# A change to a kernel

A Trainium2 kernel in Tile for eight cores. Each change is traced through the code before it is run; then its result is given, and at the end why.

## The inputs

From the reference program:

~~~python
D_MODEL = 1024
BATCH = 1
SEQ = 1024
DEPTH = 1
GRID_W = 64
HG_HEADS = 4
HG_DK = 128
HG_DV = 128
HG_W = HG_HEADS * HG_DK
HG_CHUNK = 64
AT_HEADS = 8
AT_KV_HEADS = 2
AT_GROUP = AT_HEADS // AT_KV_HEADS
AT_HD = 64
AT_W = AT_HEADS * AT_HD
AT_KV_W = AT_KV_HEADS * AT_HD
Q_BLOCK = 128
ROPE_THETA = 10000.0
ROPE_AXIS_DIM = AT_HD // 2
D_FF = 2816
CONV_W = 3
EPS = 1e-6
IN_SIZES = (HG_W, HG_W, HG_W, HG_W, HG_W,
            AT_W, AT_KV_W, AT_KV_W,
            D_MODEL, D_MODEL)
D_IN = int(sum(IN_SIZES))
IN_SPLITS = tuple(int(v) for v in np.cumsum(IN_SIZES)[:-1])
kernel_name = "hybrid_hgrn2_gqa2drope_convffn_encoder"
_first_inputs = setup_float32
_narrow_inputs = setup_float32
~~~

The reference program's inputs, by name, type and shape, before any split over the cores:

~~~text
x: bfloat16 [1, 1024, 1024]
norm1_g: bfloat16 [1, 1024]
w_in: bfloat16 [1, 1024, 5376]
hg_lb_fwd: bfloat16 [2, 512]
hg_lb_bwd: bfloat16 [2, 512]
hg_onorm_g: bfloat16 [1, 128]
q_norm_g: bfloat16 [1, 64]
k_norm_g: bfloat16 [1, 64]
w_branch_a: bfloat16 [1, 512, 1024]
w_branch_b: bfloat16 [1, 512, 1024]
w_out: bfloat16 [1, 1024, 1024]
norm2_g: bfloat16 [1, 1024]
w_up: bfloat16 [1, 1024, 5632]
conv_w: bfloat16 [1, 3, 5632]
conv_b: bfloat16 [1, 5632]
w_down: bfloat16 [1, 2816, 1024]
~~~

## The kernel

This version passes the check below.

~~~python
from contextlib import ExitStack
from itertools import cycle
import ml_dtypes
import numpy as np
import concourse.bass as bass
from concourse import mybir
from concourse.replica_groups import get_cc_xor_peer_info
BF = mybir.dt.bfloat16
FH = mybir.dt.float16
F32 = mybir.dt.float32
U8 = mybir.dt.uint8
AF = mybir.ActivationFunctionType
OP = mybir.AluOpType
AX = mybir.AxisListType
EPS = 1e-6
GROUPS = [list(range(8))]
def input_shard_spec():
    return {}
def _tables():
    bf = ml_dtypes.bfloat16
    eye = np.eye(128, dtype=np.float32)
    perm = np.stack([eye, eye[::-1]]).astype(bf)
    pos = np.arange(1024)
    inv = 10000.0 ** (-np.arange(0, 32, 2, dtype=np.float32) / 32.0)
    trig = []
    for d in range(2):
        t = pos if d == 0 else 1023 - pos
        cols = []
        for p in (t // 64, t % 64):
            ang = p.astype(np.float32)[:, None] * inv[None, :]
            cols.append((np.cos(ang), np.sin(ang)))
        cos, sin = (np.concatenate([cols[0][j], cols[1][j]], axis=1) for j in range(2))
        cs = np.stack([cos, sin], axis=1)
        trig.append(cs.reshape(8, 128, 64).transpose(1, 0, 2).reshape(128, 512))
    trig = np.stack(trig).astype(np.float16)
    hm = np.ones((8, 130), np.float32)
    hm[0, 0] = 0
    hm[7, 129] = 0
    core = np.concatenate([hm, (np.arange(8) % 2)[:, None].astype(np.float32)], axis=1).astype(bf)
    p = np.arange(128)
    amask = ((p[:, None] <= p[None, :]) & (p[:, None] // 64 == p[None, :] // 64)).astype(np.uint8)
    return perm, trig, core, amask
def kernel(tc, ins, outs):
    nc = tc.nc
    out = outs[0]
    pid = nc.partition_id()
    dirv = pid % 2
    head = pid // 2
    kvh = pid // 4
    perm_np, trig_np, core_np, amask_np = _tables()
    perm_d = nc.inline_tensor(perm_np, "c_perm")
    trig_d = nc.inline_tensor(trig_np, "c_trig")
    core_d = nc.inline_tensor(core_np, "c_core")
    amask_d = nc.inline_tensor(amask_np, "c_amask")
    x = ins["x"][0]
    w_in = ins["w_in"][0]
    w_up = ins["w_up"][0]
    w_down = ins["w_down"][0]
    V, S, G, T, Y = nc.vector, nc.scalar, nc.gpsimd, nc.tensor, nc.sync
    with ExitStack() as es:
        P = es.enter_context(tc.sbuf_pool(name="P", bufs=1))
        W = es.enter_context(tc.sbuf_pool(name="W", bufs=10))
        PS = es.enter_context(tc.psum_pool(name="PS", bufs=1))
        NB = {"s1": 2, "s2": 2, "pv": 1, "b1": 2, "gx": 1}
        def bank(shape, name="pb", tag="b1"):
            return PS.tile(shape, F32, name=name, tag=tag, bufs=NB[tag])
        esA = ExitStack()
        A = esA.enter_context(tc.sbuf_pool(name="A", bufs=1))
        esX = ExitStack()
        X = esX.enter_context(tc.sbuf_pool(name="X", bufs=1))
        perm = P.tile([128, 128], BF, name="perm")
        ident = P.tile([128, 128], BF, name="ident")
        G.dma_start(out=perm[:], in_=perm_d[bass.ds(dirv, 1), :, :].rearrange("a p f -> p (a f)"))
        nident = P.tile([128, 128], BF, name="nident")
        xall = X.tile([128, 8, 1024], BF, name="xall")
        xt = [xall[:, i, :] for i in range(8)]
        mypos = (dirv * (15 - 2 * pid) + pid) % 8
        win = X.tile([128, 8, 576], BF, name="win")
        def xload(i):
            Y.dma_start(out=xt[i][:], in_=x[bass.ds((dirv * (7 - 2 * i) + i) * 128, 128), :])
        def wcols(dst0, off, n):
            Y.dma_start(out=win[:, :, dst0:dst0 + n],
                        in_=w_in[:, bass.ds(off, n)].rearrange("(k p) c -> p k c", p=128))
        for i in range(4):
            xload(i)
        wcols(0, 1024 + dirv * 512 + head * 128, 128)
        wcols(256, 2560 + pid * 64, 64)
        wcols(320, 3072 + kvh * 64, 64)
        wcols(384, 512 + head * 128, 128)
        wcols(512, 3200 + kvh * 64, 64)
        xload(4)
        xload(5)
        xh = X.tile([2, 1024], BF, name="xh")
        Y.dma_start(out=xh[0:1, :], in_=x[bass.ds((pid * 128 + 1023) % 1024, 1), :])
        Y.dma_start(out=xh[1:2, :], in_=x[bass.ds((pid * 128 + 128) % 1024, 1), :])
        wcols(128, head * 128, 128)
        xload(6)
        xload(7)
        vrow = P.tile([128, 3, 128], BF, name="vrow")
        V.memset(vrow[0:32, 0, :], 0.0)
        epsc = P.tile([128, 1], F32, name="epsc")
        V.memset(epsc[:], EPS)
        S.preload_act_table_set("natural_log_exp_and_others")
        S.dma_start(out=vrow[0:8, 0, :], in_=ins["norm1_g"][0].rearrange("(r f) -> r f", f=128))
        S.dma_start(out=ident[:], in_=perm_d[0])
        G.dma_start(out=vrow[16:18, 0, :], in_=ins["hg_lb_fwd"][:, bass.ds(head * 128, 128)])
        G.dma_start(out=vrow[18:20, 0, :], in_=ins["hg_lb_bwd"][:, bass.ds(head * 128, 128)])
        G.dma_start(out=vrow[20:21, 0, :], in_=ins["hg_onorm_g"][:, :])
        G.dma_start(out=vrow[8:16, 0, :], in_=ins["norm2_g"][0].rearrange("(r f) -> r f", f=128))
        gqk = P.tile([128, 2, 64], BF, name="gqk")
        G.dma_start(out=gqk[:, 0, :], in_=ins["q_norm_g"][0:1, :].to_broadcast([128, 64]))
        G.dma_start(out=gqk[:, 1, :], in_=ins["k_norm_g"][0:1, :].to_broadcast([128, 64]))
        trig = A.tile([128, 8, 2, 32], FH, name="trig")
        G.dma_start(out=trig[:], in_=trig_d[bass.ds(dirv, 1), :, :].rearrange("a p (t c d) -> p (a t) c d", t=8, c=2))
        corec = P.tile([128, 131], BF, name="corec")
        G.dma_start(out=corec[:], in_=core_d[bass.ds(pid, 1), :].to_broadcast([128, 131]))
        amask = P.tile([128, 128], U8, name="amask")
        G.dma_start(out=amask[:], in_=amask_d[:, :])
        G.dma_start(out=vrow[0:44, 1, :], in_=ins["conv_w"][0, 0].rearrange("(r f) -> r f", f=128))
        G.dma_start(out=vrow[44:88, 1, :], in_=ins["conv_w"][0, 1].rearrange("(r f) -> r f", f=128))
        G.dma_start(out=vrow[0:44, 2, :], in_=ins["conv_w"][0, 2].rearrange("(r f) -> r f", f=128))
        G.dma_start(out=vrow[44:88, 2, :], in_=ins["conv_b"][0].rearrange("(r f) -> r f", f=128))
        def wtile():
            return W.tile([128, 4096], BF, name="wt", tag="wt")
        gp = []
        for i in range(5):
            t = wtile()
            tv = t[:].rearrange("p (k c) -> p k c", k=8)
            c0 = (2048, 4352, 4864, 3328, 3840)[i]
            Y.dma_start(out=tv, in_=w_in[:, c0:c0 + 512].rearrange("(k p) c -> p k c", p=128))
            gp.append(tv)
        wa = wtile()[:].rearrange("p (k c) -> p k c", k=4)
        Y.dma_start(out=wa, in_=ins["w_branch_a"][0].rearrange("(k p) c -> p k c", p=128))
        wb = wtile()[:].rearrange("p (k c) -> p k c", k=4)
        Y.dma_start(out=wb, in_=ins["w_branch_b"][0].rearrange("(k p) c -> p k c", p=128))
        wo = []
        for o in range(2):
            t = wtile()[:].rearrange("p (k c) -> p k c", k=4)
            Y.dma_start(out=t, in_=ins["w_out"][0][o * 512:(o + 1) * 512, :].rearrange("(k p) c -> p k c", p=128))
            wo.append(t)
        wu, wd = [None] * 11, [None] * 6
        def load_up(i, t, mid=None):
            t = t.rearrange("p (k g c) -> p k g c", k=8, g=2)
            for g in range(2):
                if g and mid:
                    mid()
                c0 = g * 2816 + i * 256
                Y.dma_start(out=t[:, :, g, :], in_=w_up[:, c0:c0 + 256].rearrange("(k p) c -> p k c", p=128))
            wu[i] = t
        def load_down(i, t):
            n = 4 if i < 5 else 2
            t = t.rearrange("p (k c) -> p k c", k=4)
            Y.dma_start(out=t[:, 0:n], in_=w_down[i * 512:i * 512 + n * 128, :].rearrange("(k p) c -> p k c", p=128))
            wd[i] = t
        ffn_order = []
        for i in range(6):
            ffn_order += [(load_up, 2 * i)] + ([(load_up, 2 * i + 1)] if i < 5 else []) + [(load_down, i)]
        onesm = P.tile([128, 128], BF, name="onesm")
        G.memset(onesm[:], 1.0 / 1024)
        onesh = P.tile([128, 128], BF, name="onesh")
        G.memset(onesh[:], 1.0 / 128)
        rmask = A.tile([128, 1024], BF, name="rmask")
        G.memset(rmask[:], 1.0)
        G.memset(rmask[:].rearrange("p (n c) -> p n c", c=64)[:, :, 0:1], 0.0)
        def rsqrt(dst, src, scale=1.0):
            S.activation(dst, src, AF.Ln, scale=scale, bias=epsc[:])
            S.activation(dst, dst, AF.Exp, scale=-0.5)
        uT = P.tile([128, 8, 1024], FH, name="uT", tag="uT")
        stat = A.tile([128, 16], F32, name="stat")
        permr = A.tile([128, 8, 128], FH, name="permr")
        vec = P.tile([128, 24], F32, name="vec")
        g1c, g2c, onc = vec[:, 0:8], vec[:, 8:16], vec[:, 20:21]
        corf = P.tile([128, 131], F32, name="corf")
        hmask, dflag = corf[:, 0:130], corf[:, 130:131]
        lbd = P.tile([128, 8], F32, name="lbd")
        lb, omlb, nomlb = lbd[:, 4:5], lbd[:, 5:6], lbd[:, 6:7]
        sg = A.tile([128, 1024], F32, name="sg", tag="sg")
        qh = A.tile([128, 1024], BF, name="qh")
        tok = A.tile([128, 8, 384], FH, name="tok")
        G.memset(tok[:, :, 320:384], 1.0)
        def sq_act(i):
            jk = A.tile([128, 1024], BF, name="jka", tag="ep")
            S.activation(jk[:], xt[i][:], AF.Square, scale=1.0 / 32, accum_out=stat[:, i:i + 1])
        def sq_dve(i):
            jk = A.tile([128, 1024], BF, name="jkv", tag="en")
            V.scalar_tensor_tensor(out=jk[:], in0=xt[i][:], scalar=1.0 / 1024, in1=xt[i][:],
                                   op0=OP.mult, op1=OP.mult, accum_out=stat[:, i:i + 1])
        def rs(p):
            i = p * 2
            rsqrt(stat[:, 8 + i:10 + i], stat[:, i:i + 2])
            for ii in (i, i + 1):
                V.tensor_scalar(out=permr[:, ii, :], in0=perm[:], scalar1=stat[:, 8 + ii:9 + ii], scalar2=None, op0=OP.mult)
        def tr(p, mid=None):
            for k2 in range(4):
                pt = bank([128, 2, 256], "tps", "s1" if k2 % 2 else "s2")
                for kk_ in range(2):
                    k = k2 * 2 + kk_
                    for q in range(2):
                        T.matmul(pt[:, kk_, q * 128:(q + 1) * 128], lhsT=xt[p * 2 + q][:, k * 128:(k + 1) * 128],
                                 rhs=permr[:, p * 2 + q, :], start=True, stop=True)
                for kk_ in range(2):
                    k = k2 * 2 + kk_
                    dst = uT[:, k, p * 256:(p + 1) * 256]
                    if k2 % 2 == 0:
                        S.activation(dst, pt[:, kk_, :], AF.Copy, scale=g1c[:, k:k + 1])
                    else:
                        V.tensor_scalar(out=dst, in0=pt[:, kk_, :], scalar1=g1c[:, k:k + 1], scalar2=None, op0=OP.mult)
                if k2 == 1 and mid:
                    mid()
        def tokproj(i):
            pp = bank([128, 320], "pp")
            for k in range(8):
                T.matmul(pp[:], lhsT=uT[:, k, i * 128:(i + 1) * 128], rhs=win[:, k, 256:576], start=(k == 0), stop=(k == 7))
            S.activation(tok[:, i, 0:320], pp[:], AF.Copy)
        def projp(pf, p, w0):
            for k in range(8):
                T.matmul(pf[:, (p % 2) * 256:(p % 2 + 1) * 256], lhsT=win[:, k, w0:w0 + 128], rhs=uT[:, k, p * 256:(p + 1) * 256],
                         start=(k == 0), stop=(k == 7))
        def sigmoid_exp(dst, src, tmp, scale=-1.0):
            S.activation(tmp, src, AF.Exp, scale=scale)
            S.activation(tmp, tmp, AF.Ln, bias=1.0)
            S.activation(dst, tmp, AF.Exp, scale=-1.0)
        gl = A.tile([128, 1024], F32, name="gl")
        xT = P.tile([128, 8, 130], BF, name="xT")
        uO = P.tile([128, 8, 130], FH, name="uO")
        ro = X.tile([128, 130], FH, name="ro")
        rsd = X.tile([128, 3], F32, name="rsd")
        rdiag = X.tile([128, 130], FH, name="rdiag")
        ones1 = X.tile([128, 128], FH, name="ones1")
        G.memset(ones1[:], 1.0)
        def own_rs():
            for j, pos in enumerate((mypos, (mypos + 7 + 2 * dirv) % 8, (mypos + 9 - 2 * dirv) % 8)):
                G.tensor_copy(out=rsd[:, j:j + 1], in_=stat[:, bass.ds(pos + 8, 1)])
            for j, c0, n, i0 in ((0, 1, 128, 0), (1, 0, 1, 127), (2, 129, 1, 0)):
                G.tensor_scalar(out=rdiag[:, c0:c0 + n], in0=ident[:, i0:i0 + n], scalar1=rsd[:, j:j + 1], scalar2=None, op0=OP.mult)
        cvec = P.tile([128, 176], F32, name="cvec")
        cwc = [cvec[:, 0:44], cvec[:, 44:88], cvec[:, 88:132]]
        cbc = cvec[:, 132:176]
        def own_tr(q):
            pt = bank([128, 4, 128], "xtp", "s2" if q else "s1")
            for j in range(4):
                k = q * 4 + j
                T.matmul(pt[:, j, :], lhsT=xall[:, bass.ds(mypos, 1), k * 128:(k + 1) * 128].rearrange("p a f -> p (a f)"), rhs=ident[:], start=True, stop=True)
            S.activation(xT[:, q * 4:q * 4 + 4, 1:129], pt[:], AF.Copy)
        def own_halo():
            pt = bank([128, 8, 2], "xhp", "b1")
            for k in range(8):
                T.matmul(pt[:, k, :], lhsT=xh[0:2, k * 128:(k + 1) * 128], rhs=ident[0:2, 0:2], start=True, stop=True)
            S.activation(xT[:, :, 0:130:129], pt[:], AF.Copy)
        cg = A.tile([128, 8, 2, 64], FH, name="cg")
        sgn = A.tile([128, 8, 2, 64], FH, name="sgn")
        ngqk = A.tile([128, 2, 64], BF, name="ngqk")
        G.tensor_scalar(out=ngqk[:], in0=gqk[:], scalar1=-1.0, scalar2=None, op0=OP.mult)
        for ax in range(2):
            for hh in range(2):
                d0 = ax * 32 + hh * 16
                s0 = ax * 32 + (1 - hh) * 16
                for dst, cs, g in ((cg, 0, gqk[:, :, d0:d0 + 16]), (sgn, 1, (gqk if hh else ngqk)[:, :, s0:s0 + 16])):
                    G.tensor_tensor(out=dst[:, :, :, d0:d0 + 16],
                                    in0=trig[:, :, cs:cs + 1, ax * 16:ax * 16 + 16].to_broadcast([128, 8, 2, 16]),
                                    in1=g.unsqueeze(1).to_broadcast([128, 8, 2, 16]), op=OP.mult)
        G.tensor_scalar(out=nident[:], in0=ident[:], scalar1=-1.0, scalar2=None, op0=OP.mult)
        qT = A.tile([128, 1024], FH, name="qT")
        kT = A.tile([128, 1024], FH, name="kT")
        G.memset(qT[64:128, :], 0.0)
        G.memset(kT[64:128, :], 0.0)
        G.memset(kT[64:65, :], 1.0)
        qk_t = {}
        def qk_sum(hf):
            qk = tok[:, hf * 4:hf * 4 + 4, 0:128]
            qsq = A.tile([128, 4, 128], BF, name="qsq", tag="qsq", bufs=1)
            V.tensor_tensor(out=qsq[:], in0=qk, in1=qk, op=OP.mult)
            qms = A.tile([128, 8], F32, name="qms", tag="qms", bufs=2)
            V.tensor_reduce(out=qms[:], in_=qsq[:].rearrange("p t (c d) -> p (t c) d", d=64), axis=AX.X, op=OP.add)
            qk_t[hf] = qms
        def qk_rms(hf):
            rsqrt(qk_t[hf][:], qk_t[hf][:], 1.0 / 64)
        def qk_rope(hf):
            ts = slice(hf * 4, hf * 4 + 4)
            qk = tok[:, ts, 0:128]
            qm2 = qk_t[hf][:].rearrange("p (t c) -> p t c", c=2)
            qn = A.tile([128, 4, 128], FH, name="qn", tag="qn", bufs=2)
            V.tensor_tensor(out=qn[:].rearrange("p t (c d) -> p t c d", d=64),
                            in0=qk.rearrange("p t (c d) -> p t c d", d=64),
                            in1=qm2.unsqueeze(3).to_broadcast([128, 4, 2, 64]), op=OP.mult)
            r1 = A.tile([128, 4, 128], FH, name="r1", tag="r1", bufs=1)
            V.tensor_tensor(out=r1[:], in0=qn[:], in1=cg[:, ts].rearrange("p t c d -> p t (c d)"), op=OP.mult)
            r2 = A.tile([128, 4, 128], FH, name="r2", tag="qsq", bufs=1)
            qn5 = qn[:].rearrange("p t (x h d) -> p (t x) h d", h=2, d=16)
            r25 = r2[:].rearrange("p t (x h d) -> p (t x) h d", h=2, d=16)
            sg5 = sgn[:, ts].rearrange("p t c (x h d) -> p (t c x) h d", h=2, d=16)
            for hh in range(2):
                V.tensor_tensor(out=r25[:, :, hh, :], in0=qn5[:, :, 1 - hh, :], in1=sg5[:, :, hh, :], op=OP.mult)
            qr = A.tile([128, 4, 128], FH, name="qr", tag="qn", bufs=2)
            V.tensor_tensor(out=qr[:], in0=r1[:], in1=r2[:], op=OP.add)
            qk_t[hf] = qr
        def qk_tr(hf):
            pt = bank([128, 512], "qkp", "s2")
            for j in range(4):
                T.matmul(pt[:, j * 128:(j + 1) * 128], lhsT=qk_t[hf][:, j, :], rhs=ident[:], start=True, stop=True)
            S.activation(kT[0:64, hf * 512:(hf + 1) * 512], pt[64:128, :], AF.Copy)
            S.activation(qT[0:64, hf * 512:(hf + 1) * 512], pt[0:64, :], AF.Copy, scale=0.125)
        kk = A.tile([128, 1024], BF, name="kk")
        bc = A.tile([128, 1024], F32, name="bc")
        b3 = bc[:].rearrange("p (n c) -> p n c", c=64)
        al = A.tile([128, 16], F32, name="al")
        kd = A.tile([128, 1024], BF, name="kd")
        qd = A.tile([128, 1024], BF, name="qd")
        graw = P.tile([128, 4, 130], BF, name="graw")
        gexg = P.tile([128, 8, 130], F32, name="gexg")
        gsig = P.tile([128, 20, 130], FH, name="gsig")
        og = P.tile([128, 4, 130], BF, name="og")
        nmx = A.tile([128, 2, 8], F32, name="nmx")
        kd2 = A.tile([128, 1024], BF, name="kd2")
        def smax(i, hf):
            ps = bank([128, 512], "smax", "s1")
            T.matmul(ps[:], lhsT=qT[:, i * 128:(i + 1) * 128],
                     rhs=kT[:, hf * 512:(hf + 1) * 512], start=True, stop=True)
            V.tensor_reduce(out=nmx[:, hf, i:i + 1], in_=ps[:], axis=AX.X, op=OP.max)
        def gate_units():
            n = 0
            for i in range(5):
                for c2 in range(2):
                    pg = bank([128, 2, 130], "pg", ("s2", "s2", "gx", "s1", "pv", "s1", "b1", "b1", "s2", "s2")[n])
                    for j in range(2):
                        c = c2 * 2 + j
                        for k in range(8):
                            T.matmul(pg[:, j, :], lhsT=gp[i][:, k, c * 128:(c + 1) * 128], rhs=uO[:, k, :],
                                     start=(k == 0), stop=(k == 7))
                        if j == 0:
                            yield
                    g0 = (0, 12, 16, 4, 8)[i] + c2 * 2
                    if g0 < 4:
                        S.activation(graw[:, g0:g0 + 2, :], pg[:], AF.Copy)
                    S.activation(gex(g0, g0 + 2), pg[:], AF.Exp, scale=-1.0)
                    n += 1
                    yield
        units = gate_units()
        gexp = []
        def gex(g0, g1):
            if 4 <= g0 < 12:
                return gexg[:, g0 - 4:g1 - 4, :]
            if g0 < 4:
                return gexg[:, g0:g1, :]
            return gexp[0][:, g0 - 12:g1 - 12, :]
        def gate_ln(g0, g1):
            S.activation(gex(g0, g1), gex(g0, g1), AF.Ln, bias=1.0)
        def gate_exp(g0, g1):
            S.activation(gsig[:, g0:g1, :], gex(g0, g1), AF.Exp, scale=-1.0)
        def fill(n=1):
            for _ in range(n):
                next(units, None)
        with tc.manual_schedule(engines={mybir.EngineType.Activation, mybir.EngineType.DVE, mybir.EngineType.PE}):
            vps = bank([128, 8], "vps", "gx")
            sq_act(0)
            V.scalar_tensor_tensor(out=qh[:, 0:512], in0=xt[1][:, 0:512], scalar=1.0 / 1024, in1=xt[1][:, 0:512],
                                   op0=OP.mult, op1=OP.mult, accum_out=stat[:, 1:2])
            sth = A.tile([128, 1], F32, name="sth")
            S.activation(qh[:, 512:1024], xt[1][:, 512:1024], AF.Square, scale=1.0 / 32, accum_out=sth[:])
            V.tensor_tensor(out=stat[:, 1:2], in0=stat[:, 1:2], in1=sth[:], op=OP.add)
            rs(0)
            sq_act(2)
            T.matmul(vps[:, 0:8], lhsT=vrow[0:8, 0, :], rhs=ident[0:8, 0:8], start=True, stop=True)
            V.tensor_copy(out=vec[:, 0:8], in_=vps[:])
            sq_dve(3)
            tr(0, lambda: rs(1))
            tr(1)
            f0 = bank([128, 512], "pf", "pv")
            projp(f0, 0, 0)
            projp(f0, 1, 0)
            def f_sig(hf):
                sl = slice(hf * 512, (hf + 1) * 512)
                S.activation(gl[:, sl], gl[:, sl], AF.Ln, bias=1.0)
                S.activation(sg[:, sl], gl[:, sl], AF.Exp, scale=-1.0)
                G.tensor_scalar(out=kk[:, sl], in0=sg[:, sl], scalar1=nomlb, scalar2=omlb, op0=OP.mult, op1=OP.add)
            def f_ln(hf):
                sl = slice(hf * 512, (hf + 1) * 512)
                S.activation(gl[:, sl], sg[:, sl], AF.Ln, scale=omlb, bias=lb)
            def f_scan(hf):
                sl = slice(hf * 512, (hf + 1) * 512)
                V.tensor_tensor_scan(out=bc[:, sl], data0=rmask[:, sl], data1=gl[:, sl], initial=0.0, op0=OP.mult, op1=OP.add)
                G.tensor_tensor(out=bm[:, hf * 8:hf * 8 + 8, :], in0=b3[:, hf * 8:hf * 8 + 8, :],
                                in1=b3[:, hf * 8:hf * 8 + 8, 31:32].to_broadcast([128, 8, 64]), op=OP.subtract)
            def f_exp(hf):
                sl = slice(hf * 512, (hf + 1) * 512)
                S.activation(en[:, sl], bmf[:, sl], AF.Exp, scale=-1.0)
                G.tensor_tensor(out=kd[:, sl], in0=kk[:, sl], in1=en[:, sl], op=OP.mult)
            def q_sig(hf, pq):
                sl = slice(hf * 512, (hf + 1) * 512)
                sq_ = A.tile([128, 512], F32, name="sq_", tag="sq_")
                sigmoid_exp(sq_[:], pq[:], sq_[:])
                if hf:
                    S.activation(qh[:, sl], pq[:], AF.Copy)
                    G.tensor_tensor(out=qh[:, sl], in0=qh[:, sl], in1=sq_[:], op=OP.mult)
                else:
                    V.tensor_tensor(out=qh[:, sl], in0=pq[:], in1=sq_[:], op=OP.mult)
            def q_exp(hf):
                sl = slice(hf * 512, (hf + 1) * 512)
                S.activation(ep[:, sl], bmf[:, sl], AF.Exp)
                G.tensor_tensor(out=qd[:, sl], in0=qh[:, sl], in1=ep[:, sl], op=OP.mult)
            bm = gl[:].rearrange("p (n c) -> p n c", c=64)
            bmf = gl[:]
            sq_act(4)
            tokproj(0)
            sq_dve(5)
            rs(2)
            tokproj(1)
            vps = bank([128, 32], "vpsb", "gx")
            T.matmul(vps[:, 0:32], lhsT=vrow[0:32, 0, :], rhs=ident[0:32, 0:32], start=True, stop=True)
            V.tensor_copy(out=vec[:, 8:24], in_=vps[:, 8:24])
            V.tensor_copy(out=corf[:], in_=corec[:])
            V.tensor_sub(out=lbd[:, 0:1], in0=vec[:, 16:17], in1=vec[:, 17:18])
            V.tensor_sub(out=lbd[:, 1:2], in0=vec[:, 18:19], in1=vec[:, 19:20])
            V.tensor_sub(out=lbd[:, 2:3], in0=lbd[:, 1:2], in1=lbd[:, 0:1])
            V.scalar_tensor_tensor(out=lbd[:, 4:5], in0=lbd[:, 2:3], scalar=dflag, in1=lbd[:, 0:1], op0=OP.mult, op1=OP.add)
            V.tensor_scalar(out=lbd[:, 5:6], in0=lbd[:, 4:5], scalar1=-1.0, scalar2=None, op0=OP.mult)
            tokproj(2)
            S.activation(gl[:, 0:512], f0[:], AF.Exp, scale=-1.0)
            sigmoid_exp(lbd[:, 4:6], lbd[:, 4:6], lbd[:, 0:2])
            def x67():
                sq_act(6)
                sq_dve(7)
                rs(3)
            tr(2, x67)
            tokproj(3)
            V.tensor_scalar(out=lbd[:, 6:7], in0=lbd[:, 5:6], scalar1=-1.0, scalar2=None, op0=OP.mult)
            ep = A.tile([128, 1024], BF, name="ep", tag="ep")
            en = A.tile([128, 1024], BF, name="en", tag="en")
            q0 = bank([128, 512], "pf", "gx")
            f1 = bank([128, 512], "pf", "pv")
            projp(q0, 0, 128)
            projp(q0, 1, 128)
            f_sig(0)
            tr(3)
            projp(f1, 2, 0)
            qk_sum(0)
            own_rs()
            own_tr(0)
            own_tr(1)
            own_halo()
            qk_rms(0)
            G.tensor_tensor(out=uO[:], in0=xT[:], in1=g1c.unsqueeze(2).to_broadcast([128, 8, 130]), op=OP.mult)
            tokproj(4)
            qk_rope(0)
            q_sig(0, q0)
            ps = bank([128, 130], "rpso", "s1")
            T.matmul(ps[:], lhsT=ones1[:], rhs=rdiag[:], start=True, stop=True)
            tokproj(5)
            S.activation(ro[:], ps[:], AF.Copy)
            tokproj(6)
            f_ln(0)
            tokproj(7)
            V.tensor_tensor(out=uO[:], in0=uO[:], in1=ro[:].unsqueeze(1).to_broadcast([128, 8, 130]), op=OP.mult)
            qk_tr(0)
            f_scan(0)
            projp(f1, 3, 0)
            qk_sum(1)
            qk_rms(1)
            f_exp(0)
            qk_rope(1)
            S.activation(gl[:, 512:1024], f1[:], AF.Exp, scale=-1.0)
            q1 = bank([128, 512], "pf", "gx")
            projp(q1, 2, 128)
            projp(q1, 3, 128)
            smax(0, 0)
            smax(1, 0)
            fill(1)
            qk_tr(1)
            f_sig(1)
            q_exp(0)
            f_ln(1)
            smax(2, 0)
            smax(3, 0)
            vps = bank([128, 176], "vps2", "b1")
            T.matmul(vps[:, 0:88], lhsT=vrow[0:88, 1, :], rhs=ident[0:88, 0:88], start=True, stop=True)
            T.matmul(vps[:, 88:176], lhsT=vrow[0:88, 2, :], rhs=ident[0:88, 0:88], start=True, stop=True)
            S.activation(cvec[:], vps[:], AF.Copy)
        esX.close()
        PT = esA.enter_context(tc.sbuf_pool(name="PT", bufs=1))
        gexp.append(PT.tile([128, 8, 130], F32, name="gexp"))
        nmb = PT.tile([128, 8], FH, name="nmb")
        aT = PT.tile([64, 1026], BF, name="aT")
        G.memset(aT[:, 0:1026:1025], 0.0)
        rden = PT.tile([64, 1024], F32, name="rden")
        def maxrow(hq):
            ts = slice(hq * 4, hq * 4 + 4)
            V.tensor_tensor(out=nmb[:, ts], in0=nmx[:, 0, ts], in1=nmx[:, 1, ts], op=OP.max)
        def putmax(hq):
            pm = bank([128, 512], "pm", "s2")
            for j in range(4):
                i = hq * 4 + j
                T.matmul(pm[64:65, j * 128:(j + 1) * 128], lhsT=nmb[:, i:i + 1], rhs=nident[:], start=True, stop=True)
            S.activation(qT[64:65, hq * 512:(hq + 1) * 512], pm[64:65, :], AF.Copy)
        last_exp = []
        def sexp(hq, kt):
            ps = bank([128, 512], "sexp", "s2")
            T.matmul(ps[:], lhsT=kT[:, kt * 128:(kt + 1) * 128], rhs=qT[:, hq * 512:(hq + 1) * 512], start=True, stop=True)
            pe = PT.tile([128, 512], FH, name="pe", tag="pe", bufs=6)
            last_exp[:] = [S.activation(pe[:], ps[:], AF.Exp)]
            return pe
        def pvmm(pv, kt, pe):
            T.matmul(pv[:], lhsT=tok[:, kt, 256:384], rhs=pe[:], start=(kt == 0), stop=(kt == 7))
        def attdiv(hq, pv):
            sl = slice(hq * 512, (hq + 1) * 512)
            S.activation(rden[:, sl], pv[64:128, :], AF.Ln)
            S.activation(rden[:, sl], rden[:, sl], AF.Exp, scale=-1.0)
            V.tensor_tensor(out=aT[:, 1 + hq * 512:1 + (hq + 1) * 512], in0=pv[0:64, :], in1=rden[:, sl], op=OP.mult)
        kdT = PT.tile([128, 8, 128], BF, name="kdT")
        asb = PT.tile([128, 8, 128], BF, name="asb")
        tn = PT.tile([128, 16, 128], BF, name="tn")
        oT = PT.tile([128, 1026], BF, name="oT")
        G.memset(asb[:], 0.0)
        G.memset(oT[:, 0:1026:1025], 0.0)
        def kdt(q):
            pt = bank([128, 4, 128], "kdp")
            n = 3 if q else 4
            for j in range(n):
                i = q * 4 + j
                T.matmul(pt[:, j, :], lhsT=kd2[:, i * 128:(i + 1) * 128], rhs=ident[:], start=True, stop=True)
            if q:
                T.matmul(pt[0:64, 3, :], lhsT=kd2[:, 896:960], rhs=ident[:], start=True, stop=True)
                S.activation(kdT[0:64, 7, :], pt[0:64, 3, :], AF.Copy)
            S.activation(kdT[:, q * 4:q * 4 + n, :], pt[:, 0:n, :], AF.Copy)
        def intra(q):
            pa = bank([128, 4, 128], "pa", "s1")
            pas.append(pa)
            for j in range(4):
                sl = slice((q * 4 + j) * 128, (q * 4 + j + 1) * 128)
                T.matmul(pa[:, j, :], lhsT=kd[:, sl], rhs=qd[:, sl], start=True, stop=True)
        def amsk(q):
            V.copy_predicated(out=asb[:, q * 4:q * 4 + 4, :], mask=amask[:].unsqueeze(1).to_broadcast([128, 4, 128]), data=pas[q][:])
        pu, pas = {}, []
        def umm(q):
            for o in range(2):
                pu[q, o] = bank([128, 4, 128], "pu%d" % o, "s1" if q else "b1")
            for j in range(8):
                n = q * 8 + j
                if n < 15:
                    hp = (n % 2) * 64
                    T.matmul(pu[q, n % 2][:, j // 2, :], lhsT=kdT[hp:hp + 64, n // 2, :], rhs=tok[hp:hp + 64, n // 2, 128:256],
                             start=True, stop=True)
        def state(n):
            src = pu[n // 8, n % 2][:, (n % 8) // 2, :]
            if n == 0:
                V.tensor_copy(out=tn[:, 1, :], in_=src)
            else:
                V.scalar_tensor_tensor(out=tn[:, n + 1, :], in0=tn[:, n, :], scalar=al[:, n:n + 1], in1=src,
                                       op0=OP.mult, op1=OP.add)
        def omm(hf):
            po = bank([128, 512], "po", "s1" if hf else "b1")
            for j in range(4):
                i = hf * 4 + j
                T.matmul(po[:, j * 128:(j + 1) * 128], lhsT=tok[:, i, 128:256], rhs=asb[:, i, :],
                         start=(j == 0), stop=False, skip_group_check=True)
            for j in range(8):
                n = hf * 8 + j
                if n:
                    T.matmul(po[:, j * 64:(j + 1) * 64], lhsT=tn[:, n, :], rhs=qd[:, n * 64:(n + 1) * 64],
                             start=False, stop=(j == 7), skip_group_check=True)
            if hf:
                V.tensor_copy(out=oT[:, 1 + hf * 512:1 + (hf + 1) * 512], in_=po[:])
            else:
                S.activation(oT[:, 1 + hf * 512:1 + (hf + 1) * 512], po[:], AF.Copy)
        snd = P.tile([128, 8, 130], BF, name="snd")
        recv = P.tile([128, 8, 130], BF, name="recv")
        sndb = P.tile([64, 8, 130], BF, name="sndb")
        recvb = P.tile([64, 8, 130], BF, name="recvb")
        def put(sn, src, i, eng):
            slot = dirv * (7 - 2 * i) + i
            eng.tensor_copy(out=sn[:, bass.ds(slot, 1), :], in_=src[:, i * 128:i * 128 + 130].unsqueeze(1))
        with tc.manual_schedule(engines={mybir.EngineType.PE, mybir.EngineType.DVE}):
            smax(0, 1)
            fill(1)
            smax(1, 1)
            fill(1)
            smax(2, 1)
            fill(1)
            smax(3, 1)
            maxrow(0)
            f_scan(1)
            q_sig(1, q1)
            smax(4, 0)
            fill(1)
            putmax(0)
            smax(4, 1)
            fill(1)
            pv = bank([128, 512], "pv0", "pv")
            pes = []
            for kt in range(8):
                pes.append(sexp(0, kt))
                if kt == 0:
                    G.tensor_tensor(out=al[:, 0:15].unsqueeze(2), in0=bm[:, 0:15, 63:64], in1=b3[:, 1:16, 31:32], op=OP.add)
                    with tc.issue_after(last_exp[0].ins):
                        S.activation(al[:, 0:15], al[:, 0:15], AF.Exp)
                        f_exp(1)
                    kd2v, kdv = (t[:, 0:960].rearrange("p (n c) -> p n c", c=64) for t in (kd2, kd))
                    for n0, n1 in ((0, 8), (8, 15)):
                        G.tensor_tensor(out=kd2v[:, n0:n1, :], in0=kdv[:, n0:n1, :],
                                        in1=al[:, n0:n1].unsqueeze(2).to_broadcast([128, n1 - n0, 64]), op=OP.mult)
                if kt < 6:
                    smax(5 + kt // 2, kt % 2)
                if kt == 2:
                    with tc.issue_after(last_exp[0].ins):
                        q_exp(1)
                if kt in (3, 5):
                    kdt(kt // 4)
                if kt:
                    pvmm(pv, kt - 1, pes[kt - 1])
                if kt == 6:
                    maxrow(1)
                    putmax(1)
                if kt == 6:
                    intra(0)
                    intra(1)
                    amsk(0)
                    amsk(1)
                if kt == 7:
                    umm(0)
                    for n in range(8):
                        state(n)
            pv0, pv = pv, bank([128, 512], "pv1", "gx")
            pes0, pes = pes, []
            for kt in range(8):
                pes.append(sexp(1, kt))
                if kt == 0:
                    pvmm(pv0, 7, pes0[7])
                    attdiv(0, pv0)
                if kt in (1, 2):
                    fill(1)
                if kt >= 2:
                    pvmm(pv, kt - 2, pes[kt - 2])
                if kt == 3:
                    umm(1)
                    for n in range(8, 15):
                        state(n)
                if kt == 5:
                    omm(0)
                    for i in range(3):
                        put(snd, oT, i, G)
                    for i in range(3):
                        put(sndb, aT, i, G)
                if kt in (5, 6):
                    fill(1)
                if kt in (3, 5):
                    with tc.issue_after(last_exp[0].ins):
                        (gate_ln if kt == 3 else gate_exp)(0, 4)
            V.scalar_tensor_tensor(out=og[:], in0=graw[:], scalar=onc, in1=gsig[:, 0:4, :], op0=OP.mult, op1=OP.mult)
            pvmm(pv, 6, pes[6])
            omm(1)
            pvmm(pv, 7, pes[7])
            for i in range(3, 8):
                put(snd, oT, i, V)
            with tc.issue_after(last_exp[0].ins), tc.manual_schedule(engines={mybir.EngineType.Activation}):
                attdiv(1, pv)
                fill(2)
                gate_ln(12, 20)
                fill(2)
                gate_exp(12, 20)
                fill(5)
            for i in range(3, 8):
                put(sndb, aT, i, V)
        with tc.collective(replica_groups=GROUPS, shared_outs=[recv[:], recvb[:]], sems=2) as cc:
            incs = [cc.remote_dma_broadcast_einops(rc[:], sn[:], remote_sem=sem, rearrange="R p S f -> S p R f")
                    for sn, rc, sem in ((snd, recv, cc.sems[0]), (sndb, recvb, cc.sems[1]))]
            for rc, sem, inc in zip((recv, recvb), cc.sems, incs):
                cc.wait_inc(sem, inc, acquire=[rc[:]])
        esA.close()
        ut2 = P.tile([128, 2, 4096], BF, name="ut2", tag="uT")
        W2 = es.enter_context(tc.sbuf_pool(name="W2", bufs=5))
        gate_dma = P.tile([64, 8], BF, name="gate_dma")
        with tc.manual_schedule(engines={mybir.EngineType.SP}):
            def gate_load():
                Y.dma_start(out=gate_dma[:], in_=sndb[:, :, 0])
            for i, (ld, a) in enumerate(ffn_order):
                if i == 5:
                    gate_load()
                if i < 2:
                    ld(a, ut2[:, i, :])
                elif 8 <= i < 13:
                    ld(a, W2.tile([128, 4096], BF, name="wt2", tag="wt2")[:])
                else:
                    ld(a, wtile()[:])
        B = es.enter_context(tc.sbuf_pool(name="B", bufs=1))
        with tc.manual_schedule(engines={mybir.EngineType.Activation, mybir.EngineType.DVE, mybir.EngineType.PE}):
            oh = B.tile([128, 4, 130], BF, name="oh")
            rv = recv[:].rearrange("p (h d) f -> p h d f", d=2)
            V.tensor_tensor(out=oh[:], in0=rv[:, :, 0, 0:130], in1=rv[:, :, 1, 129::-1], op=OP.add)
            osq = B.tile([128, 4, 130], BF, name="osq")
            V.tensor_tensor(out=osq[:], in0=oh[:], in1=oh[:], op=OP.mult)
            sga, sgb = gsig[:, 4:12, :], gsig[:, 12:20, :]
            ohg = B.tile([128, 4, 130], BF, name="ohg")
            rb = B.tile([128, 4, 130], BF, name="rb")
            rbv = recvb[:].rearrange("p (h d) f -> p h d f", d=2)
            V.tensor_copy(out=rb[0:64, :, :], in_=rbv[:, :, 0, :])
            V.tensor_copy(out=rb[64:128, :, :], in_=rbv[:, :, 1, 129::-1])
            G.tensor_tensor(out=ohg[:], in0=oh[:], in1=og[:], op=OP.mult)
            rot = cycle(("s1", "s1", "b1", "b1", "s2", "s2"))
            def rbank(shape, name):
                return bank(shape, name, next(rot))
            ors = B.tile([128, 4, 130], F32, name="ors")
            oa = B.tile([128, 4, 130], BF, name="oa")
            for q in range(2):
                ps = rbank([128, 2, 130], "ops")
                T.matmul(ps[:], lhsT=onesh[:], rhs=osq[:, q * 2:q * 2 + 2, :], start=True, stop=True)
                rsqrt(ors[:, q * 2:q * 2 + 2, :], ps[:])
            fill(1)
            for g0 in (4, 8):
                gate_ln(g0, g0 + 4)
                gate_exp(g0, g0 + 4)
            mT = B.tile([128, 8, 130], BF, name="mT")
            tbs = []
            for c2 in range(4):
                pb_ = rbank([128, 2, 130], "yb")
                for j in range(2):
                    c = c2 * 2 + j
                    for k in range(4):
                        T.matmul(pb_[:, j, :], lhsT=wb[:, k, c * 128:(c + 1) * 128], rhs=rb[:, k, :],
                                 start=(k == 0), stop=(k == 3))
                tb = B.tile([128, 2, 130], F32, name="tb", tag="tb", bufs=4)
                V.tensor_tensor(out=tb[:], in0=sgb[:, c2 * 2:c2 * 2 + 2, :], in1=pb_[:], op=OP.mult)
                if c2 < 2:
                    qs = slice(c2 * 2, c2 * 2 + 2)
                    V.tensor_tensor(out=oa[:, qs, :], in0=ohg[:, qs, :], in1=ors[:, qs, :], op=OP.mult)
                tbs.append(tb)
            for c2 in range(4):
                pa_ = rbank([128, 2, 130], "ya")
                for j in range(2):
                    c = c2 * 2 + j
                    for k in range(4):
                        T.matmul(pa_[:, j, :], lhsT=wa[:, k, c * 128:(c + 1) * 128], rhs=oa[:, k, :],
                                 start=(k == 0), stop=(k == 3))
                ta = B.tile([128, 2, 130], F32, name="ta", tag="ta", bufs=2)
                V.tensor_tensor(out=ta[:], in0=sga[:, c2 * 2:c2 * 2 + 2, :], in1=pa_[:], op=OP.mult)
                (G if c2 % 2 == 0 else V).tensor_tensor(out=mT[:, c2 * 2:c2 * 2 + 2, :], in0=ta[:], in1=tbs[c2][:], op=OP.add)
            hh_ = B.tile([128, 22, 128], BF, name="hh")
            pd = [bank([128, 512], "pd%d" % hf, ("gx", "pv")[hf]) for hf in range(2)]
            pd = {0: pd[0], 1: pd[0], 2: pd[1]}
            x2 = B.tile([128, 8, 130], F32, name="x2")
            x2b = B.tile([128, 8, 128], BF, name="x2b")
            hn = B.tile([128, 8, 130], FH, name="hn")
            hr = B.tile([128, 8, 130], FH, name="hr")
            sq2 = B.tile([128, 8, 130], BF, name="sq2")
            rp = rbank([128, 130], "rp")
            wps = [rbank([128, 2, 130], "wo") for _ in range(4)]
            def wo_mm(c2, ks):
                for j in range(2):
                    c = c2 * 2 + j
                    for k in ks:
                        T.matmul(wps[c2][:, j, :], lhsT=wo[k // 4][:, k % 4, c * 128:(c + 1) * 128], rhs=mT[:, k, :],
                                 start=(k == 0 and j == 0), stop=(k == 7 and j == 1), skip_group_check=True)
            wo_mm(0, range(4))
            wo_mm(1, range(4))
            for c2 in range(4):
                wo_mm(c2, range(4, 8) if c2 < 2 else range(8))
                cs = slice(c2 * 2, c2 * 2 + 2)
                V.tensor_tensor(out=x2[:, cs, :], in0=wps[c2][:], in1=xT[:, cs, :], op=OP.add)
                S.activation(sq2[:, cs, :], x2[:, cs, :], AF.Square)
                G.tensor_tensor(out=hr[:, cs, :], in0=x2[:, cs, :], in1=g2c[:, cs].unsqueeze(2).to_broadcast([128, 2, 130]), op=OP.mult)
                if c2:
                    S.activation(x2b[:, cs.start - 2:cs.start, :], x2[:, cs.start - 2:cs.start, 1:129], AF.Copy)
            G.tensor_copy(out=x2b[:, 6:8, :], in_=x2[:, 6:8, 1:129])
            RAW = 2
            ups = {j: rbank([128, 2, 130], "up") for j in range(RAW)}
            def up_mm(j, src, ks, skip=False):
                for g in (1, 0):
                    for k in ks:
                        T.matmul(ups[j][:, g, :], lhsT=wu[j // 2][:, k, g, (j % 2) * 128:(j % 2) * 128 + 128], rhs=src[:, k, :],
                                 start=(k == 0 and (g == 1 or not skip)), stop=(k == 7 and (g == 0 or not skip)), skip_group_check=skip)
            for k in range(6):
                T.matmul(rp[:], lhsT=onesm[:], rhs=sq2[:, k, :], start=(k == 0), stop=False)
            up_mm(0, hr, range(6), True)
            for k in range(6, 8):
                T.matmul(rp[:], lhsT=onesm[:], rhs=sq2[:, k, :], start=False, stop=(k == 7))
            up_mm(0, hr, range(6, 8), True)
            up_mm(1, hr, range(8))
            def resid(q):
                for c in range(2):
                    o = (q * 2 + c) % 4 if q < 3 else c
                    T.matmul(pd[q][:, o * 128:(o + 1) * 128], lhsT=x2b[:, q * 2 + c, :], rhs=ident[:],
                             start=(o == 0), stop=False, skip_group_check=True)
            for q in range(3):
                resid(q)
            rf = B.tile([128, 130], F32, name="rf")
            rsqrt(rf[:], rp[:])
            S.preload_act_table_set("silu_and_others")
            rh = B.tile([128, 130], FH, name="rh")
            V.tensor_tensor(out=rh[:], in0=rf[:], in1=hmask, op=OP.mult)
            for q in range(2):
                V.tensor_tensor(out=hn[:, q * 4:q * 4 + 4, :], in0=hr[:, q * 4:q * 4 + 4, :],
                                in1=rh[:].unsqueeze(1).to_broadcast([128, 4, 130]), op=OP.mult)
            for j in range(RAW):
                un = B.tile([128, 2, 130], F32, name="un%d" % j, tag="tb", bufs=4)
                V.tensor_tensor(out=un[:], in0=ups[j][:], in1=rh[:].unsqueeze(1).to_broadcast([128, 2, 130]), op=OP.mult)
                ups[j] = un
        COLS = ((0, 256), (256, 256), (512, 256), (768, 256))
        SENDS = ((0, 256, 0), (256, 256, 1), (512, 256, 2), (768, 128, 3), (896, 128, 3))
        def down(j, c0, n):
            o = c0 % 512 if c0 < 768 else 0
            T.matmul(pd[c0 // 256][:, o:o + n], lhsT=hh_[:, j, :], rhs=wd[j // 4][:, j % 4, c0:c0 + n],
                     start=False, stop=(j == 21), skip_group_check=True)
        cv = {}
        def up(j):
            if j < 19:
                ups[j] = rbank([128, 2, 130], "up")
                up_mm(j, hn, range(8))
                return
            ups[j] = {g: rbank([128, 130], "up") for g in (1, 0)}
            for g in (1, 0):
                for k in range(8):
                    T.matmul(ups[j][g][:], lhsT=wu[j // 2][:, k, g, (j % 2) * 128:(j % 2) * 128 + 128], rhs=hn[:, k, :],
                             start=(k == 0), stop=(k == 7))
        def conv(j):
            u = ups.pop(j)
            ps = u if j >= 19 else {g: u[:, g, :] for g in (1, 0)}
            a = {}
            for g in (1, 0):
                ct = g * 22 + j
                a[g] = B.tile([128, 128], F32, name="c0", tag="c0", bufs=4)
                S.activation(a[g][:], ps[g][:, 0:128], AF.Identity, scale=cwc[0][:, ct:ct + 1], bias=cbc[:, ct:ct + 1])
            for g, t in ((1, 1), (0, 1), (1, 2), (0, 2)):
                ct = g * 22 + j
                b = B.tile([128, 128], F32, name="c%d" % t, tag="c%d" % t, bufs=4)
                V.scalar_tensor_tensor(out=b[:], in0=ps[g][:, t:t + 128], scalar=cwc[t][:, ct:ct + 1], in1=a[g][:],
                                       op0=OP.mult, op1=OP.add)
                a[g] = b
            cv[j] = a
        def gate(j):
            c = cv.pop(j)
            sl_ = B.tile([128, 128], F32, name="sl_", tag="sl_", bufs=3)
            S.activation(sl_[:], c[1][:], AF.Silu)
            (G if j < 21 else V).tensor_tensor(out=hh_[:, j, :], in0=c[0][:], in1=sl_[:], op=OP.mult)
        osb = B.tile([128, 1024], BF, name="osb")
        everyt = P.tile([128, 8192], BF, name="every", tag="uT")
        outv = out[0].rearrange("(r p) f -> p r f", p=128)
        with tc.manual_schedule(engines={mybir.EngineType.PE, mybir.EngineType.DVE, mybir.EngineType.Activation}):
            done = 0
            for j in range(22):
                if j >= RAW:
                    up(j)
                conv(j)
                if j >= 1:
                    gate(j - 1)
                while done < (j - 3 if j < 10 else j - 2):
                    down(done, 0, 512)
                    done += 1
            gate(21)
            down(19, 0, 512)
            for j in range(8):
                down(j, 512, 256)
            down(20, 0, 512)
            down(8, 512, 256)
            down(21, 0, 512)
            S.activation(osb[:, 0:256], pd[0][:, 0:256], AF.Copy)
            V.tensor_copy(out=osb[:, 256:512], in_=pd[0][:, 256:512])
            for j in range(9, 22):
                down(j, 512, 256)
            V.tensor_copy(out=osb[:, 512:768], in_=pd[2][:, 0:256])
            S.dma_start(out=outv[:, 0, 0:512], in_=osb[:, 0:512])
            S.dma_start(out=outv[:, 0, 512:768], in_=osb[:, 512:768])
            for c in (6, 7):
                pl = rbank([128, 128], "pd3")
                T.matmul(pl[:], lhsT=x2b[:, c, :], rhs=ident[:], start=True, stop=False)
                for j in range(22):
                    T.matmul(pl[:], lhsT=hh_[:, j, :], rhs=wd[j // 4][:, j % 4, c * 128:c * 128 + 128], start=False, stop=(j == 21))
                if c == 6:
                    V.tensor_copy(out=osb[:, 768:896], in_=pl[:])
                else:
                    S.activation(osb[:, 896:1024], pl[:], AF.Copy)
            S.dma_start(out=outv[:, 0, 768:1024], in_=osb[:, 768:1024])
        ehs = [everyt[:, c0 * 8:(c0 + n) * 8].rearrange("p (r f) -> p r f", r=8) for c0, n in COLS]
        with tc.collective(replica_groups=GROUPS, shared_outs=ehs, sems=4) as cc:
            for arm in tc.SwitchCoreId([mybir.EngineType.Pool, mybir.EngineType.SP], n=128):
                rank = arm.logical % 8
                for c0, n, i in SENDS:
                    if rank:
                        eh, sem = ehs[i], cc.sems[i]
                        peer = get_cc_xor_peer_info(arm.logical, rank)
                        cc.remote_dma(eh[:, rank, c0 % 256:c0 % 256 + n], osb[:, c0:c0 + n], remote_sem=sem, pid=peer.peer_pid,
                                      routing_id=peer.peer_routing_id, dma_engine_mask=peer.peer_dma_mask)
                if rank == 0:
                    cc.wait_entry_barrier(synchronizes=[gate_dma[:]])
                    inc = sum(bin(get_cc_xor_peer_info(arm.logical + r, r).peer_dma_mask).count("1") for r in range(1, 8))
                    for (c0, n), eh, sem in zip(COLS, ehs, cc.sems):
                        cc.wait_inc(sem, inc * (1 + (c0 == 768)), acquire=[eh])
                    with tc.manual_schedule(engines={mybir.EngineType.SP}):
                        for (c0, n), eh in zip(COLS, ehs):
                            Y.dma_start(out=outv[:, 1:8, c0:c0 + n], in_=eh[:, 1:8, :])
~~~

## The check

Each version is built for the chip and then run in the instruction-level simulator with its race detector on. The run must end, and the outputs must be finite and agree with the reference within bounds. A version can fail by a data race, a semaphore race, a deadlock, NaN or inf, wrong values, a read of memory that it has not written, or a refusal by the build. The simulator fills memory that was never written with NaN and refuses most reads of bytes that still belong to an earlier tile. Tile gives a tile its slot at its first write; tiles of one tag take their slots in the order in which the code first writes them, while other ready work may be reordered; a deadlock over slots is found when the kernel is built.

## Change 1, to the kernel above

~~~diff
--- before.py
+++ after.py
@@ -317,6 +317,16 @@
             T.matmul(ps[:], lhsT=qT[:, i * 128:(i + 1) * 128],
                      rhs=kT[:, hf * 512:(hf + 1) * 512], start=True, stop=True)
             V.tensor_reduce(out=nmx[:, hf, i:i + 1], in_=ps[:], axis=AX.X, op=OP.max)
+        def smax2(i):
+            ps = []
+            for hf, tag in ((0, "s1"), (1, "b1")):
+                ps.append(bank([128, 512], "smax", tag))
+                T.matmul(ps[hf][:], lhsT=qT[:, i * 128:(i + 1) * 128],
+                         rhs=kT[:, hf * 512:(hf + 1) * 512], start=True, stop=True)
+            half = A.tile([128, 512], BF, name="half", tag="half", bufs=2)
+            S.activation(half[:], ps[0][:], AF.Copy)
+            V.tensor_tensor_scan(out=half[:], data0=half[:], data1=ps[1][:], initial=-3e38, op0=OP.max, op1=OP.max)
+            V.tensor_copy(out=nmb[:, i:i + 1], in_=half[:, 511:512])
         def gate_units():
             n = 0
             for i in range(5):
@@ -469,8 +479,6 @@
             f_sig(1)
             q_exp(0)
             f_ln(1)
-            smax(2, 0)
-            smax(3, 0)
             vps = bank([128, 176], "vps2", "b1")
             T.matmul(vps[:, 0:88], lhsT=vrow[0:88, 1, :], rhs=ident[0:88, 0:88], start=True, stop=True)
             T.matmul(vps[:, 88:176], lhsT=vrow[0:88, 2, :], rhs=ident[0:88, 0:88], start=True, stop=True)
@@ -484,7 +492,8 @@
         rden = PT.tile([64, 1024], F32, name="rden")
         def maxrow(hq):
             ts = slice(hq * 4, hq * 4 + 4)
-            V.tensor_tensor(out=nmb[:, ts], in0=nmx[:, 0, ts], in1=nmx[:, 1, ts], op=OP.max)
+            if hq == 0:
+                V.tensor_tensor(out=nmb[:, 0:2], in0=nmx[:, 0, 0:2], in1=nmx[:, 1, 0:2], op=OP.max)
         def putmax(hq):
             pm = bank([128, 512], "pm", "s2")
             for j in range(4):
@@ -573,16 +582,15 @@
             fill(1)
             smax(1, 1)
             fill(1)
-            smax(2, 1)
+            smax2(2)
             fill(1)
-            smax(3, 1)
+            smax2(3)
             maxrow(0)
             f_scan(1)
             q_sig(1, q1)
-            smax(4, 0)
+            smax2(4)
             fill(1)
             putmax(0)
-            smax(4, 1)
             fill(1)
             pv = bank([128, 512], "pv0", "pv")
             pes = []
@@ -597,8 +605,8 @@
                     for n0, n1 in ((0, 8), (8, 15)):
                         G.tensor_tensor(out=kd2v[:, n0:n1, :], in0=kdv[:, n0:n1, :],
                                         in1=al[:, n0:n1].unsqueeze(2).to_broadcast([128, n1 - n0, 64]), op=OP.mult)
-                if kt < 6:
-                    smax(5 + kt // 2, kt % 2)
+                if kt < 3:
+                    smax2(5 + kt)
                 if kt == 2:
                     with tc.issue_after(last_exp[0].ins):
                         q_exp(1)
~~~

### Trace

1. The hunks in order.
 - A new `smax2(i)`: one bank of tag `s1`, one of tag `b1`, two matmuls, a new tag `half` in pool `A` (BF, [128, 512], bufs=2), an ACT copy, a DVE scan, and a DVE copy into `nmb[:, i:i+1]`.
 - The first scheduled block loses `smax(2, 0)` and `smax(3, 0)`.
 - `maxrow` writes only `nmb[:, 0:2]`, and only for hq 0.
 - The second block has `smax2(2)`, `smax2(3)` and `smax2(4)` in place of `smax(2, 1)`, `smax(3, 1)`, `smax(4, 0)` and `smax(4, 1)`.
 - The loop calls `smax2(5 + kt)` for kt < 3 in place of six `smax` calls.

2. Names. `smax2` uses `nmb`, which is bound only after `esX.close()`. Is it called earlier? Its first call is `smax2(2)` in the second block, after `nmb = PT.tile([128, 8], FH, name="nmb")`. Both belong to the same enclosing function, so the closure finds it. `ps` is a local list, so no outer `ps` is disturbed. Pool `A` is still open, since `esA.close()` follows the first collective.

3. Coverage of `nmb`. `putmax(0)` reads columns 0 to 3 and `putmax(1)` columns 4 to 7.
 - Columns 0 and 1: `maxrow(0)` reads `nmx[:, 0, 0:2]`, written by `smax(0, 0)` and `smax(1, 0)` in the first block, and `nmx[:, 1, 0:2]`, written by `smax(0, 1)` and `smax(1, 1)`. No other `nmx` column is read now.
 - Columns 2, 3 and 4: `smax2(2)`, `smax2(3)`, `smax2(4)`.
 - Columns 5, 6 and 7: kt 0, 1 and 2.
 Each writer precedes its reader: columns 0 to 3 before `putmax(0)`, and 4 to 7 before kt == 6. The eight columns are covered without a hole.

4. Are the scores read before row 64 of `qT` gets its maximum? `smax2(2)` and `smax2(3)` read `qT` columns 256 to 511 before `putmax(0)` writes `qT[64:65, 0:512]`. `smax2(4)` to `smax2(7)` read columns 512 to 1023, whose row 64 is written at kt == 6, after `smax2(7)` at kt == 2. Until then the row holds the zero of `G.memset(qT[64:128, :], 0.0)`. The scores are therefore raw ones, and the later write is a tracked write-after-read on the tile.

5. The scan. With op0 = op1 = max, step t gives max(max(half[t], state), ps1[t]). From -3e38, element 511 is the maximum over the 512 keys of hf 0 and the 512 of hf 1. -3e38 is within fp32 and bf16 range. Does a bf16 output lose anything? A maximum only selects, so errors do not build up; whether the state is rounded at each step or only on output, the result is a score rounded to bf16. It then goes to fp16 in `nmb`, which holds ordinary scores.

6. Does the rounded maximum alter the attention? `putmax` places its negative in `qT` row 64, and `kT` row 64 is 1, so every key of a query receives the same shift. `pvmm` takes numerator and denominator from the same `pe`, the denominator from the ones in `tok[:, :, 320:384]`. The shift cancels in `attdiv`. A bf16 rounding of at most about 1/256 relative makes the greatest exponential only slightly different from 1, far from the fp16 limit. Values stand.

7. Operands. The ACT copy reads fp32 PSUM and writes bf16 SBUF. The scan reads one SBUF tensor and one PSUM tensor; the Trainium skill's PSUM page allows a VectorE instruction at most one tensor input from PSUM, and only `ps[1]` lies there. A bf16 `data0` beside an fp32 `data1` also occurs in `f_scan`, with `rmask` and `gl`. `half` is both `data0` and `out` at the same address and dtype. The VectorE page's danger for overlap comes from the 2-port modes; a PSUM source rules these out, and the overlap is exact rather than shifted. Element t is consumed before position t is written.
 Does a builder check refuse a scan written as bf16? No printed line shows one against max; the Trainium skill does not say. A check on accumulation would bear on sums. This remains a residual risk.

8. Ordering within `smax2`. The scan reads what ACT wrote, and the copy reads element 511 just written by the same engine. The VectorE page warns that same-engine read-after-write needs a semaphore; all these go through tile accesses, which the framework tracks. ACT reads the `s1` bank and DVE the `b1` bank, so there is no two-engine access to one bank; the matmul into each bank is ordered before its reader.

9. PSUM slots and deadlock. Banks are 2 + 2 + 2 + 1 + 1 = 8, unchanged. `b1` in writing order: `vps2`, then `smax2(2)` to `smax2(7)`, then `kdt(0)` at kt 3, `kdt(1)` at kt 5, and the two of `umm(0)` at kt 7. `vps2` is released by the ACT copy into `cvec`. Each `smax2` `b1` bank is released by its scan, which needs the ACT copy of the `s1` bank. PE writes both matmuls together, so neither bank awaits a later PE instruction.
 `s1`: `smax(0, 1)`, `smax(1, 1)`, six of `smax2`, then `intra`'s two at kt 6. Each `smax2` bank is released by the ACT copy.

10. Could ACT or DVE order close a cycle? The second block fixes PE and DVE only, so ACT may take the `half` copy when its matmul is ready; the `issue_after` edges bind only the instructions within those blocks. The DVE order is scan 2, copy 2, scan 3, copy 3, `maxrow(0)`, `f_scan(1)`, scan 4, copy 4, scans 5 to 7. `f_scan(1)` waits for `f_ln(1)`, already issued on ACT in the first block. The third `half` (i = 4) waits for the copy of i = 2, which is earlier on DVE and needs nothing of i = 4. At kt 0 the sequence `sexp`, al, `f_exp(1)` needs `f_scan(1)`, which precedes scan 5. No wait points forward.

11. The fill counts are unchanged: three fills before `f_scan(1)` and two around `putmax(0)`. So gate units keep their tags; unit 2 still takes `gx` after `q_sig(1, q1)`.

12. Space, in bytes per partition before padding. P is 44374 and W is 81920. A was about 52770 and becomes 54818. X is about 28436, so the first phase could reach about 209550, against about 208 KiB; padding adds a few hundred. In fact `half` is first written once X gives way to PT, whose tiles sum to about 26712, so the peak there is lower. The later phase, P + W + W2 (40960) + B (about 44188), is 211442, already larger and unaffected. Other tiles of an outer pool, such as `snd` in P, also first appear after inner pools open.

13. Weighing. Every `nmb` column has a writer before its reader, the shift cancels, and slots are released without a cycle. The riskiest new access is the in-place bf16 scan reading `ps[1]` from PSUM; it is closed by `data0=half[:], data1=ps[1][:]` having a single PSUM input and exact overlap. The remaining doubt is an unseen builder check on scan precision. The forecast is a pass.

Verdict before the run: it passes the check (chance of passing: 83 in 100).

### Result

The version passed the check.

## Why change 1 passed

A near version was refused by the build:

~~~text
ValueError: Not enough space for pool "X" with 27.84375 kb per partition, max_allocated=0 in MemoryType.SB. There was 24.84375 kb per partition left
Pool allocated at kernel.py:85
~~~

From that version to this one:

~~~diff
--- before.py
+++ after.py
@@ -318,5 +318,4 @@
                      rhs=kT[:, hf * 512:(hf + 1) * 512], start=True, stop=True)
             V.tensor_reduce(out=nmx[:, hf, i:i + 1], in_=ps[:], axis=AX.X, op=OP.max)
-        smx = A.tile([128, 6, 512], BF, name="smx")
         def smax2(i):
             ps = []
@@ -327,5 +326,6 @@
             half = A.tile([128, 512], BF, name="half", tag="half", bufs=2)
             S.activation(half[:], ps[0][:], AF.Copy)
-            V.tensor_tensor_scan(out=smx[:, i - 2, :], data0=half[:], data1=ps[1][:], initial=-3e38, op0=OP.max, op1=OP.max)
+            V.tensor_tensor_scan(out=half[:], data0=half[:], data1=ps[1][:], initial=-3e38, op0=OP.max, op1=OP.max)
+            V.tensor_copy(out=nmb[:, i:i + 1], in_=half[:, 511:512])
         def gate_units():
             n = 0
@@ -495,7 +495,4 @@
             if hq == 0:
                 V.tensor_tensor(out=nmb[:, 0:2], in0=nmx[:, 0, 0:2], in1=nmx[:, 1, 0:2], op=OP.max)
-            i0 = 0 if hq == 0 else 2
-            n = 2 if hq == 0 else 4
-            V.tensor_copy(out=nmb[:, i0 + 2:i0 + 2 + n].unsqueeze(2), in_=smx[:, i0:i0 + n, 511:512])
         def putmax(hq):
             pm = bank([128, 512], "pm", "s2")
~~~

Space in SBUF is the narrow place. `smax2` needs somewhere in pool `A` for its copy and scan. In this version that is only `half = A.tile([128, 512], BF, name="half", tag="half", bufs=2)`, 2048 bytes per partition, because the scan writes back into `half` and column 511 goes straight to `nmb[:, i:i + 1]`.

The near version scanned into `smx = A.tile([128, 6, 512], BF, name="smx")`, a further 6 * 512 * 2 = 6144 bytes, 6 KiB. Its message gives `X` 24.84375 KiB where 27.84375 is needed, 3 KiB short. Dropping `smx` returns 6 KiB, so 30.84375 KiB is left and `X` fits with 3 KiB to spare.

The deciding rule follows from the message taken with the pool sums: a pool's whole size is reserved while it is open. `smx` would first be written after `esX.close()`, yet it counted against `X`. The SBUF page's roughly 208 KiB usable agrees with that budget.

The values hold too: max only selects, the shift cancels between numerator and denominator in `attdiv`, and only `ps[1]` of the scan's inputs lies in PSUM.

The trace in hindsight. Step 12 decided the space question: its 209550 bytes recount to 209518 before padding, since the tiles of `A` sum to 52740 rather than about 52770. The comparison with about 208 KiB stands, and the near message implies 3072 bytes spare in the end. It is true in step 12 that `half` is first written once `X` has given way to `PT`, and that the tiles of `PT` sum to less than those of `X`. False is the inference drawn there with "In fact", that the late first write keeps `half` out of the first phase and so lowers the peak. The message shows the late-written `smx` charged while `X` was open, so `half` counts there as well, and the first-phase sum is the one that holds. Step 13 named the in-place scan as riskiest and left the space margin out. Step 7 left a builder check on a bf16 scan open, since no printed line decides it; the pass settles that doubt for this scan. For the chip nothing was run.

To carry over. When a change adds a tile with a tag of its own to an outer pool, count its full bytes, times its `bufs`, against the room left for every pool opened inside that one, even if the tile is first written after the inner pool closes.
